# A change to a kernel

A Trainium2 kernel in Tile. Each change is traced through the code before it is run; then its result is given, and at the end why.

## The inputs

From the reference program:

~~~python
D_MODEL = 1024
BATCH = 1
SEQ = 128
DEPTH = 2
DEC_BATCH = 1
DEC_SEQ = 256
PAST_LEN = 128
GRID_W = 64
Q_BLOCK = 128
D_FF = 2816
N_MOD = 9
EPS = 1e-6
ROPE_BASE = 10000.0
A_HEADS = 6
A_KV_HEADS = 2
A_HEAD_DIM = 64
B_HEADS = 4
B_KEY_DIM = 32
B_VAL_DIM = 64
B_GATE_RANK = 16
B_GATE_TAU = 16.0
B_CHUNK = 64
C_HEADS = 4
C_QK_DIM = 48
C_VAL_DIM = 2 * C_QK_DIM
A_WIDTH = A_HEADS * A_HEAD_DIM
B_WIDTH = B_HEADS * B_VAL_DIM
C_WIDTH = C_HEADS * C_VAL_DIM
MIX_WIDTH = A_WIDTH + B_WIDTH + C_WIDTH
PROJ_SPLITS = (A_WIDTH, A_KV_HEADS * A_HEAD_DIM, A_KV_HEADS * A_HEAD_DIM,
               B_HEADS * B_KEY_DIM, B_HEADS * B_KEY_DIM, B_WIDTH, 2 * B_GATE_RANK, B_WIDTH,
               2 * C_HEADS * C_QK_DIM, 2 * C_HEADS * C_QK_DIM, C_WIDTH)
PROJ_WIDTH = sum(PROJ_SPLITS)
kernel_name = 'hybrid_dit_prefix_ctx_step'
~~~

The reference program's inputs, by name, type and shape:

~~~text
x_prompt: float32 [1, 128, 1024]
x_sample: float32 [1, 256, 1024]
c: float32 [1, 1024]
cache_a_k: float32 [1, 2, 128, 2, 64]
cache_a_v: float32 [1, 2, 128, 2, 64]
cache_c_k: float32 [1, 2, 128, 4, 96]
cache_c_v: float32 [1, 2, 128, 4, 96]
state_gla: float32 [1, 2, 2, 4, 32, 64]
c_ctx: float32 [1024]
w_ada: float32 [2, 1024, 9216]
b_ada: float32 [2, 9216]
g_norm: float32 [2, 3, 1024]
w_ffn_gate: float32 [2, 2, 1024, 2816]
w_ffn_up: float32 [2, 2, 1024, 2816]
w_ffn_down: float32 [2, 2, 2816, 1024]
w_in: float32 [2, 1024, 2592]
g_a_q: float32 [2, 64]
g_a_k: float32 [2, 64]
w_gla_up: float32 [2, 2, 16, 128]
b_gla: float32 [2, 2, 128]
g_gla: float32 [2, 64]
g_c_q: float32 [2, 2, 48]
g_c_k: float32 [2, 2, 48]
lam_c: float32 [2, 4, 48]
g_c_out: float32 [2, 96]
w_out: float32 [2, 1024, 1024]
~~~

## The kernel

This version passes the check below. Parts that the changes do not touch are left out, as marked.

~~~python
import math
from contextlib import ExitStack
import numpy as np
import concourse.bass as bass
import concourse.tile as tile
from concourse import mybir
F32 = mybir.dt.float32
F32R = mybir.dt.float32r
I32 = mybir.dt.int32
U8 = mybir.dt.uint8
AF = mybir.ActivationFunctionType
ALU = mybir.AluOpType
AX = mybir.AxisListType
PSUM = bass.MemoryType.PSUM
P = 128
D = 1024
KT = 8
SEQ = 128
LAT = 256
T = SEQ + LAT
DEPTH = 2
FF = 2816
MF = FF // P
GRID_W = 64
EPS = 1e-6
LAM_INIT = [0.8 - 0.6 * math.exp(-0.3 * l) for l in range(DEPTH)]
A_PERM = (0, 3, 1, 4, 2, 5)
LEVELS = (64, 32, 16, 8, 4, 2, 1)
TAU = 16.0
DK = 32 ** -0.5
WCOL = 1024
K_ID, K_ONE, K_2I, K_BON, K_MSK = 0, 128, 256, 320, 448
K_CA = K_MSK
K_SA = K_CA + 128
K_CC = K_SA + 128
K_SC = K_CC + 96
K_END = K_SC + 96
S_C, S_BADA, S_GN, S_BG, S_GG, S_GCO = 0, 16, 160, 208, 212, 214
S_GV = 216
S_END = S_GV + 2 * 320
TW = T + 2
NRAW = 5
NADA = 4
NS = 2
N512 = 7
DCH = ((0, 8), (8, 16), (16, 22))
NHP = 18
NPR = 4
NPT = 3
ADA = (((2, 3, 4, 5, 6, 7), 19, 17, 0, 22), ((8, 9, 10, 11, 12), 16, 20, 3, 21), ((13, 14, 15, 16), 8, 20, 3, 21), ((17,), 0, 20, 3, 21))
PMM = (1, 1, 1, 0, 1, 0, 0, 0, 0, 1, 0, 0, 0, 0, 0, 0)
BC = ((0, 1), (1, 1), (2, 1), (0, 2))
SPL = 4
NRM = (0, 1)
HV = (1, 1, 1, 1, 1, 1, 1, 1)
ORDER = (
    ("ha br bq hb bk wq bv lg rq de wk st L0 rk L1 cx wa wv L2 c0 L3 c1 L4 c2 ra L5 L6 n0 s0 c3 n1 p0a ax "
     "s1 p0b p1a go o0 p1b p2a o1 p2b o2").split(),
    ("br ha hb bq bk bv lg L0 wq rq wk de L1 st rk L2 wa cx wv L3 c0 ra L4 c1 c2 L5 c3 n0 L6 p0a p0b ax "
     "p1a o0 go s0 p1b p2a p2b o1 n1 s1 o2").split(),
)
KORD = (
    ("c0 c1 c2 c3 b0 b1 a0 a1 a2").split(),
    ("a0 b0 b1 c0 c1 a1 c2 c3 a2").split(),
)
def build(tc, ins, outs):
    nc = tc.nc
    ctx = ExitStack()
    with ctx:
        _build(ctx, tc, nc, ins, outs)
def _build(ctx, tc, nc, I, O):
    V, S, G, PE = nc.vector, nc.scalar, nc.gpsimd, nc.tensor
    const = ctx.enter_context(tc.tile_pool(name="const", bufs=1))
    xp = ctx.enter_context(tc.tile_pool(name="xp", bufs=1))
    hp = ctx.enter_context(tc.tile_pool(name="hp", bufs=NHP))
    wp = ctx.enter_context(tc.tile_pool(name="wp", bufs=1))
    np_ = ctx.enter_context(tc.tile_pool(name="nrm", bufs=1))
    ps_mm = ctx.enter_context(tc.tile_pool(name="psm", bufs=3, space=PSUM))
    ps_ax = ctx.enter_context(tc.tile_pool(name="psx", bufs=3, space=PSUM))
    ps_ad = ctx.enter_context(tc.tile_pool(name="psa", bufs=1, space=PSUM))
    turn = {"mm": 0, "ax": 0, "own": {"mm": ("both",), "ax": ()}}
    def bank(pool, tag):
        own = turn["own"][tag]
        i = turn[tag] % (3 + len(own))
        turn[tag] += 1
        if i < 3:
            return pool.tile([P, 512], F32, tag=tag, name=tag)
        return ps_ad.tile([P, 512], F32, tag=own[i - 3], name=own[i - 3])
    def mmps():
        return bank(ps_mm, "mm")
    def axps():
        return bank(ps_ax, "ax")
    sp = const.tile([P, S_END], F32, name="sp")
    cc = const.tile([P, 16], F32, name="cc")
    nc.sync.dma_start(out=cc, in_=I["sp"][:, S_C:S_C + 16])
    csil = const.tile([P, KT, 32], F32, name="csil")
    V.memset(csil, 0.0)
    S.activation(out=csil[:, :, 0:2], in_=cc.rearrange("p (k c) -> p k c", c=2), func=AF.Silu)
    cst = const.tile([P, K_END], F32, name="cst")
    msk = const.tile([P, 6, 64], U8, name="msk")
    nlam = const.tile([P, DEPTH], F32, name="nlam")
    x = [xp.tile([P, T], F32, name=f"x{k}") for k in range(KT)]
# ... lines 103 to 105 left out
    two_i = cst[:, K_2I:K_2I + 64]
    def load_consts(i):
        for t, n, c in ((sp, "sp", S_GV), (cst, "cst", K_BON)):
            cols = slice(c, None) if i else slice(0, c)
            nc.sync.dma_start(out=t[:, cols], in_=I[n][:, cols])
    def load_consts2(w):
# ... lines 112 to 119 left out
        V.tensor_tensor(out=lv[:, :, 0, :], in0=lv[:, :, 0, :], in1=lv[:, :, 1, :], op=ALU.mult)
        lm = np_.tile([P, 4], F32, tag="lm", name="lm")
        V.tensor_reduce(out=lm, in_=lv[:, :, 0, :], axis=AX.X, op=ALU.add)
        S.activation(out=lm, in_=lm, func=AF.Exp)
# ... lines 124 to 128 left out
    mod = [const.tile([P, KT, 2], F32, name=f"mod{g}") for g in range(18)]
# ... lines 130 to 132 left out
    def ada_q(q, ks, pool):
        if ks[0] == 0:
            ada_state[q] = ps_ad.tile([P, 512], F32, tag="ada", name="ada")[:, :256]
        ps = ada_state[q]
        for i in ks:
            w = pool.tile([P, WCOL], F32, tag="araw", bufs=NADA, name="araw")
            nc.sync.dma_start(out=w, in_=I["w01"][q, i])
            for j in range(4):
                pi = PE.matmul(ps[32 * j:32 * j + 32, :], lhsT=csil[:, 2 * i + j // 2, :], rhs=w[:, 256 * j:256 * j + 256],
                               start=(i == 0), stop=(i == 3))
        return pi
    def ada_q_end(q):
        sb = ht()[:, :256]
        V.tensor_scalar(out=sb, in0=ada_state[q], scalar1=0.5, scalar2=None, op0=ALU.mult)
        tp = axps()
        sel = two_i.rearrange("p (m r) -> p m r", m=2)[:, :, 0:2]
        for c in range(2):
            pi = PE.matmul(tp[:, 4 * c:4 * c + 4].rearrange("p (m r) -> p m r", m=2), lhsT=sb[:, c * P:(c + 1) * P],
                           rhs=sel, start=True, stop=True)
        tv = tp[:, :8].rearrange("p (c m r) -> p c m r", c=2, m=2)
        for m in range(2):
            ada_vec(m, tv[:, :, m, :], 2 * q, 2 * q + 2)
        return pi
    def cond_rows(pool):
        cb = pool.tile([P, 2, WCOL], F32, tag="cb", name="cb")
        nc.sync.dma_start(out=cb, in_=I["cb"])
        S.activation(out=cb, in_=cb, func=AF.Silu)
        return cb
    def cond_rows_pe(pool):
        cb = pool.tile([P, 2, WCOL], F32, tag="cb", name="cb")
        on = np_.tile([P, P], F32R, tag="rstd", name="on")
        of = ht()[:, :P]
# ... lines 165 to 169 left out
        for c in range(2):
            cr.append(wp.tile([P, WCOL], F32, tag="wraw", bufs=NRAW, name="wraw").bitcast(F32R))
# ... lines 172 to 175 left out
        def bcast(i):
            c, w = i // 2, slice(512 * (i % 2), 512 * (i % 2) + 512)
            ps = axps()
            PE.matmul(ps, lhsT=on[0:64], rhs=cr[c][0:64, w], start=True, stop=True)
            S.activation(out=cb[:, c, w], in_=ps, func=AF.Silu)
        return cb, bcast
    class AdaStream:
        def __init__(self, plan, pool):
            ms, self.n1, self.s1, self.j0, self.j1 = plan
            self.todo = [(m, f) for m in ms for f in range(KT)]
            self.n0 = len(self.todo) - self.n1
            self.pool, self.cb = pool, None
            self.loaded, self.acc = [], None
        def up(self, s, v):
            self.step(self.n1 + int(self.n0 * max(0, self.s1 - 1 - s) / self.s1), v)
        def down(self, j, v):
            self.step(int(self.n1 * min(1, max(0, self.j1 - 1 - j) / (self.j1 - self.j0))), v)
        def step(self, left, v):
            with tc.issue_after(v.ins):
                for m, f, w in self.loaded:
                    self.add(m, f, w)
            self.loaded = []
            while len(self.todo) > left:
                self.load(*self.todo.pop(0))
        def load(self, m, f):
            if self.cb is None:
                self.cb = cond_rows(self.pool)
            w = self.pool.tile([P, WCOL], F32, tag="araw", bufs=NADA, name="araw")
            nc.sync.dma_start(out=w, in_=I["w_adat"][m // 9, m % 9, f])
            self.loaded.append((m, f, w))
        def add(self, m, f, w):
            if f == 0:
                self.acc = self.pool.tile([P, KT, 2], F32, tag="aacc", bufs=2, name="aacc")
            for c in range(2):
                junk = self.pool.tile([P, WCOL], F32, tag="junk", name="junk")
                V.scalar_tensor_tensor(out=junk, in0=w, scalar=1.0, in1=self.cb[:, c, :], op0=ALU.mult, op1=ALU.mult,
                                       accum_out=self.acc[:, f, c:c + 1])
            if f == KT - 1:
                ada_vec(m, self.acc, 0, KT)
    def ada_end(ms, ps, sb):
        np_ = 64 * len(ms)
        V.tensor_copy(sb[:np_], ps[:np_])
        tp = axps()
        for q in range(4):
            PE.transpose(tp[:, q * P:q * P + np_], sb[:np_, q * P:(q + 1) * P], ident[:np_, :np_])
        tv = tp.rearrange("p (q m h r) -> p m h q r", q=4, m=2, h=2)
        for j, m in enumerate(ms):
            for h in range(2):
                ada_vec(m, tv[:, j, h, :, 0:2], 4 * h, 4 * h + 4)
    def ada_vec(m, ps, k0, k1):
# ... lines 226 to 229 left out
        V.tensor_tensor(out=mod[m][:, ks, :], in0=ps,
                        in1=sp[:, b + k0:b + k1][:, :, None].to_broadcast([P, w, 2]), op=ALU.add)
        if mm % 3 == 1:
            if k0 == 0:
                aeff[l, n] = const.tile([P, KT, 2], F32, name=f"ae{l}{n}")
# ... lines 235 to 238 left out
        elif mm % 3 == 2:
            if n == 1:
                gate[l, n] = mod[m]
            else:
                if k0 == 0:
                    gate[l, n] = const.tile([P, KT, 2], F32, name=f"gt{l}{n}")
                V.tensor_scalar(out=gate[l, n][:, ks, :], in0=mod[m][:, ks, :], scalar1=0.5, scalar2=None, op0=ALU.mult)
    def shift(l, n):
        return mod[l * 9 + 3 * n]
    def load_split(src, cols=WCOL):
        raw = wp.tile([P, WCOL], F32, tag="wraw", bufs=NRAW, name="wraw")
        di = nc.sync.dma_start(out=raw[:, :cols] if len(src.shape) == 2 else
                               raw[:, :cols].rearrange("p (j c) -> p j c", j=src.shape[1]), in_=src)
        hi = wp.tile([P, WCOL], F32R, tag="whi", bufs=3, name="whi")
        lo = wp.tile([P, WCOL], F32R, tag="wlo", bufs=3, name="wlo")
        S.activation(out=hi[:, :cols], in_=raw[:, :cols], func=AF.Copy)
        vi = V.tensor_tensor(out=lo[:, :cols], in0=raw[:, :cols], in1=hi[:, :cols].bitcast(F32), op=ALU.subtract)
        return hi, lo, vi, di
    def mm3(ps, lh, ll, rh, rl, start, stop):
        PE.matmul(ps, lhsT=lh, rhs=rh, start=start, stop=False)
        PE.matmul(ps, lhsT=lh, rhs=rl, start=False, stop=False)
        return PE.matmul(ps, lhsT=ll, rhs=rh, start=False, stop=stop)
    def newton(pool, ss, n, scale, parts, tag):
        m = pool.tile([P, n], F32, tag=tag + "m", name="nm")[:parts]
        V.tensor_scalar(out=m, in0=ss, scalar1=scale, scalar2=EPS, op0=ALU.mult, op1=ALU.add)
        s = pool.tile([P, n], I32, tag=tag + "s", name="ns")[:parts]
        V.tensor_scalar(out=s, in0=m.bitcast(I32), scalar1=1, scalar2=None, op0=ALU.logical_shift_right)
        y = pool.tile([P, n], F32, tag=tag + "y", bufs=2, name="ny")[:parts]
        V.tensor_scalar(out=y.bitcast(I32), in0=s, scalar1=-1.0, scalar2=float(0x5f3759df), op0=ALU.mult, op1=ALU.add)
        mh = pool.tile([P, n], F32, tag=tag + "h", name="nh")[:parts]
        V.tensor_scalar(out=mh, in0=m, scalar1=-0.5, scalar2=None, op0=ALU.mult)
        for _ in range(3):
            a = pool.tile([P, n], F32, tag=tag + "a", name="na")[:parts]
            V.tensor_tensor(out=a, in0=y, in1=y, op=ALU.mult)
            V.tensor_tensor(out=a, in0=a, in1=mh, op=ALU.mult)
            y2 = pool.tile([P, n], F32, tag=tag + "y", bufs=2, name="ny")[:parts]
            V.scalar_tensor_tensor(out=y2, in0=a, scalar=1.5, in1=y, op0=ALU.add, op1=ALU.mult)
            y = y2
        return y
    def rsq_bcast(pool, srcs, cols, scale, parts, tag, t, r):
        n = len(srcs)
        nb = cols // 32
        for i, s in enumerate(srcs):
            V.transpose(out=t[:, i, :], in_=s)
        y = newton(pool, t.rearrange("p n (a b) -> p (n a) b", b=32)[:, :, 0], n * nb, scale, parts, tag)
        V.transpose(out=r.rearrange("p n (a b) -> p (n a) b", b=32),
                    in_=y[:, :, None].to_broadcast([parts, n * nb, 32]))
        return r
    def ht():
        return np_.tile([P, TW], F32, tag="ht", bufs=4, name="ht")
    def accum_sq(acc, k):
        if k == 0:
            S.activation(out=acc, in_=x[k], func=AF.Square)
        else:
            sq = ht()[:, :T]
            S.activation(out=sq, in_=x[k], func=AF.Square)
            V.tensor_tensor(out=acc, in0=acc, in1=sq, op=ALU.add)
    def new_acc():
        return np_.tile([P, T], F32, tag="acc", name="acc")
    GRP = ((0, SEQ, 0), (SEQ, T, 1))
    def h_pair(w):
        return [hp.tile([P, TW], F32R, tag="h", name="h")[:, :w] for _ in range(2)]
    def make_u(l, n, k):
        hi, lo = h_pair(TW)
        ae, sh = aeff[l, n][:, k, :], shift(l, n)[:, k, :]
        for a, b, c in GRP:
            ai = S.activation(out=hi[:, a:b], in_=x[k][:, a:b], func=AF.Copy, scale=ae[:, c:c + 1])
        G.tensor_copy(hi[:, T:TW], sh)
        for a, b, c in GRP:
            vi = V.scalar_tensor_tensor(out=lo[:, a:b], in0=x[k][:, a:b], scalar=ae[:, c:c + 1],
                                        in1=hi[:, a:b].bitcast(F32), op0=ALU.mult, op1=ALU.subtract)
        G.tensor_tensor(out=lo[:, T:TW], in0=sh, in1=hi[:, T:TW].bitcast(F32), op=ALU.subtract)
        return hi, lo, ai, vi
    def make_rstd(acc, ps=None):
        if ps is None:
            ps = axps()
        PE.matmul(ps[:, :T], lhsT=ones, rhs=acc, start=True, stop=True)
        t = ht()[:, :T]
        V.transpose(out=t, in_=ps[:, :T])
        y = newton(np_, t.rearrange("p (a b) -> p a b", b=32)[:, :, 0], T // 32, 1.0 / D, P, "n")
        r = np_.tile([P, T], F32, tag="rstd", name="rstd")
        V.transpose(out=r.rearrange("p (a b) -> p a b", b=32), in_=y[:, :, None].to_broadcast([P, T // 32, 32]))
        return r
    def make_h(l, n, k, r):
        t = ht()[:, :T]
        hi, lo = h_pair(T)
        ae, sh = aeff[l, n][:, k, :], shift(l, n)[:, k, :]
        if HV[k]:
            xr = ht()[:, :T]
            G.tensor_tensor(out=xr, in0=x[k], in1=r, op=ALU.mult)
            for a, b, c in GRP:
                S.activation(out=hi[:, a:b], in_=xr[:, a:b], func=AF.Identity, bias=sh[:, c:c + 1],
                             scale=ae[:, c:c + 1])
            if HV[k] == 1:
                for a, b, c in GRP:
                    V.tensor_scalar(out=t[:, a:b], in0=xr[:, a:b], scalar1=ae[:, c:c + 1], scalar2=sh[:, c:c + 1],
                                    op0=ALU.mult, op1=ALU.add)
            else:
                for a, b, c in GRP:
                    S.activation(out=t[:, a:b], in_=xr[:, a:b], func=AF.Identity, bias=sh[:, c:c + 1],
                                 scale=ae[:, c:c + 1])
            V.tensor_tensor(out=lo, in0=t, in1=hi.bitcast(F32), op=ALU.subtract)
            return hi, lo
        for a, b, c in GRP:
            V.scalar_tensor_tensor(out=t[:, a:b], in0=x[k][:, a:b], scalar=ae[:, c:c + 1], in1=r[:, a:b],
                                   op0=ALU.mult, op1=ALU.mult)
        for a, b, c in GRP:
            S.activation(out=hi[:, a:b], in_=t[:, a:b], func=AF.Identity, bias=sh[:, c:c + 1])
        for a, b, c in GRP:
            V.scalar_tensor_tensor(out=lo[:, a:b], in0=t[:, a:b], scalar=sh[:, c:c + 1],
                                   in1=hi[:, a:b].bitcast(F32), op0=ALU.add, op1=ALU.subtract)
        return hi, lo
    def bias_cols(ps, scale=1.0, parts=P):
        b = np_.tile([P, 2], F32, tag="bc", bufs=4, name="bc")[:parts]
        S.activation(out=b, in_=ps[:parts, T:TW], func=AF.Copy, scale=scale)
        return b
    def add_x(l, n, m, ps):
        for a, b, c in GRP:
            vi = V.scalar_tensor_tensor(out=x[m][:, a:b], in0=ps[:, a:b], scalar=gate[l, n][:, m, c:c + 1],
                                        in1=x[m][:, a:b], op0=ALU.mult, op1=ALU.add)
        return vi
    def end_tile(l, n, m, ps, acc, nxt, us):
        vi = add_x(l, n, m, ps)
        if nxt is None:
            nc.sync.dma_start(out=O["y"][m], in_=x[m])
        else:
            if us is not None:
                us.append(make_u(*nxt, m))
            accum_sq(acc, m)
        return vi
    def ffn(l, i, us, acc, nxt):
        n = 2 * i
        with tc.tile_pool(name=f"ffn{l}{i}", bufs=1) as fp:
# ... lines 372 to 374 left out
            def weights(m, hf=None):
                if hf is None:
                    return [load_split(I["wgu"][l, i, j, m]) for j in range(2)]
                w = load_split(I["wgu"][l, i, :, m].rearrange("j p c -> p j c")[:, :, 256 * hf:256 * hf + 256], 512)
                return [(w[0][:, 256 * j:256 * j + 256], w[1][:, 256 * j:256 * j + 256], w[2], w[3]) for j in range(2)]
            def gate_up(m, pgu, ws, k0=0, k1=KT, mix=False, mid=None):
                ks = range(k0, k1)
                for k, j in ([(k, j) for k in ks for j in range(2)] if mix else [(k, j) for j in range(2) for k in ks]):
                    c = slice((k - k0) * P, (k - k0 + 1) * P)
                    pi = mm3(pgu[j][:, :TW], ws[j][0][:, c], ws[j][1][:, c], us[k][0], us[k][1], k == 0, k == KT - 1)
                    if mid is not None and (k, j) == (k1 - 1, 0):
                        with tc.issue_after(pi.ins):
                            mid()
                return pi
            def swiglu(m, pgu, pi):
                pg, pu = pgu
                s = fp.tile([P, 512], F32, tag="s", bufs=2, name="s")[:, :T]
# ... lines 392 to 395 left out
                u = fp.tile([P, T], F32, tag="u", bufs=2, name="u")
# ... lines 397 to 401 left out
                hi = fp.tile([P, T], F32R, tag="a", bufs=2 * MF, name="ahi")
                S.activation(out=hi, in_=s, func=AF.Copy)
                lo = fp.tile([P, T], F32R, tag="a", bufs=2 * MF, name="alo")
# ... lines 405 to 407 left out
                if (l, i) == (0, 0) and m == 3:
                    sv["w"] = w2 = fp.tile([P, WCOL], F32, tag="araw", bufs=NADA, name="araw")
# ... lines 410 to 429 left out
                def head(q):
                    ws = weights(0, q)
                    xs = ((0, 1), (2, 3), (4, 5, 6, 7), ())[q]
                    for k in xs:
                        nc.sync.dma_start(out=x[k], in_=I["x"][k])
                    pi = ada_q_end(q)
                    for k in (2 * q, 2 * q + 1):
                        us.append(make_u(0, 0, k))
                    with tc.issue_after(us[-1][2].ins), tc.issue_after(us[-1][3].ins):
                        for k in xs:
                            accum_sq(acc, k)
                    return ws
# ... lines 442 to 481 left out
    def mixing(l, us, acc, nxt):
        turn["own"] = {"mm": (), "ax": ("both", "ada")}
        r_ = make_rstd(acc)
        with tc.tile_pool(name=f"mix{l}", bufs=1) as mp:
            def mt(shape, tag, bufs=1, dt=F32):
                return mp.tile(shape, dt, tag=tag, bufs=bufs, name=tag)
            def t512(n=512):
                return mt([P, 512], "t5", N512)[:, :n]
# ... lines 490 to 510 left out
            sbr = mt([P, 2, T], "sbr")
            def proj_t(i, dst, func, parts=P, scale=1.0):
                w = load_split(I["wit"][l, i])
                ps = mmps()
                for k in range(KT):
                    mm3(ps[:, :TW], w[0][:, k * P:(k + 1) * P], w[1][:, k * P:(k + 1) * P], us[k][0], us[k][1],
                        k == 0, k == KT - 1)
                t = t512(T)[:parts]
                V.tensor_tensor(out=t, in0=ps[:parts, :T], in1=r_[:parts], op=ALU.mult)
                bc = bias_cols(ps, scale, parts)
                for a, b, c in GRP:
                    S.activation(out=dst[:, a:b], in_=t[:, a:b], func=func, bias=bc[:, c:c + 1], scale=scale)
            def proj_m(name, n, kper):
                ps = [mmps()[:, :n] for _ in range(3)]
                for k0 in range(0, KT, kper):
                    w = load_split(I[name][l, k0 // kper], kper * n)
                    for k in range(k0, k0 + kper):
                        c = (k - k0) * n
                        for t in range(3):
                            tt = slice(t * P, (t + 1) * P)
                            mm3(ps[t], hs[k][0][:, tt], hs[k][1][:, tt], w[0][:, c:c + n], w[1][:, c:c + n],
                                k == 0, k == KT - 1)
                return ps
            def b_r():
                for i in range(2):
                    proj_t(2 + i, sbr[:, i, :], AF.Silu)
            c01 = [mt([P, 3, 129], f"c{d}") for d in range(2)]
            c0, c1 = c01
            it = 1.0 / TAU
            def decays():
                tc.keep_in_program_order(S.preload_act_table_set("natural_log_exp_and_others"))
                for d in range(2):
                    ps = axps()[:, :T]
                    PE.matmul(ps, lhsT=wup[:, d, :], rhs=bg, start=True, stop=True)
                    bias = sp[:, S_BG + 2 * l + d:S_BG + 2 * l + d + 1]
                    zb = mt([P, 2, T], "e", 3)
                    zb, ab = zb[:, 0, :], zb[:, 1, :]
                    S.activation(out=zb, in_=ps, func=AF.Identity, bias=bias)
                    S.activation(out=ab, in_=ps, func=AF.Abs, bias=bias)
                    S.activation(out=ab, in_=ab, func=AF.Exp, scale=-1.0)
                    S.activation(out=ab, in_=ab, func=AF.Ln, bias=1.0)
                    V.scalar_tensor_tensor(out=zb, in0=zb, scalar=0.0, in1=ab, op0=ALU.min, op1=ALU.subtract)
                    V.memset(c01[d][:, :, 0:1], 0.0)
                    for c in range(3):
                        z = zb[:, c * P:(c + 1) * P]
                        V.tensor_tensor_scan(out=c01[d][:, c, 1:129], data0=z, data1=z, initial=0.0,
                                             op0=ALU.add, op1=ALU.bypass)
            hs = []
            def norm_h(a, b):
                for k in range(a, b):
                    hs.append(make_h(l, 1, k, r_))
            def qk_norm(pss, parts, n, d):
# ... lines 563 to 565 left out
                for t, ps in enumerate(pss):
                    xg = t512()
                    for c, hn, gd, g in parts:
                        V.tensor_tensor(out=xg[:, c:c + hn * gd].rearrange("p (h d) -> p h d", h=hn),
                                        in0=ps[:, c:c + hn * gd].rearrange("p (h d) -> p h d", h=hn),
                                        in1=g[:, None, :].to_broadcast([P, hn, gd]), op=ALU.mult)
                    sq = t512(w)
                    S.activation(out=sq, in_=ps, func=AF.Square)
                    V.tensor_reduce(out=ss[:, t, :], in_=sq.rearrange("p (h d) -> p h d", h=n), axis=AX.X, op=ALU.add)
                    xs.append(xg[:, :w].rearrange("p (h d) -> p h d", h=n))
                y = newton(mp, ss.rearrange("p a b -> p (a b)"), 24, 1.0 / d, P, "q")
                return xs, [y[:, 8 * t:8 * t + 8][:, :, None].to_broadcast([P, n, d]) for t in range(3)]
            def rope(dst, src, n, d, t, ck, sk):
                m = d // 4
                cs = cst[:, ck + t * d:ck + (t + 1) * d]
                sn = cst[:, sk + t * d:sk + (t + 1) * d]
                r1 = t512(n * d).rearrange("p (h d) -> p h d", h=n)
                r2 = t512(n * d).rearrange("p (h d) -> p h d", h=n)
                G.tensor_tensor(out=r1, in0=src, in1=cs[:, None, :].to_broadcast([P, n, d]), op=ALU.mult)
                sv = src.rearrange("p h (f a m) -> p h f a m", f=2, a=2)
                rv = r2.rearrange("p h (f a m) -> p h f a m", f=2, a=2)
                nv = sn.rearrange("p (f a m) -> p f a m", f=2, a=2)
                for a in range(2):
                    V.tensor_tensor(out=rv[:, :, :, a, :], in0=sv[:, :, :, 1 - a, :],
                                    in1=nv[:, None, :, a, :].to_broadcast([P, n, 2, m]), op=ALU.mult)
                V.tensor_tensor(out=dst, in0=r1, in1=r2, op=ALU.add)
            def smax(ps):
                mx = mt([P, 1], "mx", 4)
                V.tensor_reduce(out=mx, in_=ps, axis=AX.X, op=ALU.max, negate=True)
                p = mt([P, T], "p", NPR)
                sm = mt([P, 1], "sm", 4)
                S.activation(out=p, in_=ps, func=AF.Exp, bias=mx, accum_out=sm)
                rs = mt([P, 1], "rs", 4)
                V.reciprocal(rs, sm)
                return p, rs
            def smax_x(ps, n, f=None):
# ... lines 602 to 613 left out
                return p
            def to_pt(p, n, dst):
                ps = (mmps if PMM[12] else axps)()
                for i in range(n):
                    pi = PE.transpose(ps[:, i * P:(i + 1) * P], p[:, i, :], ident)
                S.activation(out=dst, in_=ps[:, :n * P].rearrange("p (a b) -> p a b", a=n), func=AF.Copy)
                return pi
            ptx = mt([P, 2, 3, P], "ptx")
            def a_ctx(g):
                r = slice(64 * g, 64 * g + 64)
                ps = (mmps if PMM[11] else axps)()[:, :T].rearrange("p (a b) -> p a b", a=3)
                for i in range(3):
                    PE.matmul(ps[:, i, :], lhsT=qta[r, i, 0:P], rhs=ktx[r, :], start=True, stop=True)
                to_pt(smax_x(ps, 3), 3, ptx[:, g])
# ... lines 628 to 641 left out
            def a_out(i, pts):
# ... lines 643 to 651 left out
                hi = hp.tile([P, TW], F32R, tag="h", name="ohi")[:, :T]
                S.activation(out=hi, in_=po, func=AF.Copy)
                lo = hp.tile([P, TW], F32R, tag="h", name="olo")[:, :T]
# ... lines 655 to 657 left out
            def c_ctx():
                pr = []
                for m in range(2):
                    r = slice(64 * m, 64 * m + 64)
                    ps = (mmps if PMM[3] else axps)().rearrange("p (a b) -> p a b", a=4)
                    for h in range(4):
                        PE.matmul(ps[:, h, :], lhsT=qtc[r, h, 0:P], rhs=ktc[r, h, T:T + P], start=True, stop=True)
                    pr.append(smax_x(ps, 4, nl if m else None))
                V.tensor_tensor(out=pr[0], in0=pr[0], in1=pr[1], op=ALU.add)
                ptc_.append(mt([P, 2, 3, P], "ptx").rearrange("p a b c -> p (a b) c")[:, 0:4, :])
                to_pt(pr[0], 4, ptc_[0])
# ... lines 669 to 696 left out
            def c_first(j):
                cp[j] = mt([P, 2, T], "oc", 2)[:96], mt([P, 2, T], "pt", NPT)[:96], []
                c_next(j, 0)
            def c_next(j, i):
                oc, osq, pss = cp[j]
                c_head(2 * j + i, oc[:, i, :], osq[:, i, :], pss)
            def c_norm(j):
                oc, osq, pss = cp[j]
                r = rsq_bcast(mp, pss, T, 1.0 / 96, 96, "c", osq, osq)
                V.scalar_tensor_tensor(out=oc, in0=oc, scalar=gco[:96], in1=r, op0=ALU.mult, op1=ALU.mult)
            def c_split(j):
                oc = cp[j][0]
                for i in range(2):
                    hi = hp.tile([P, TW], F32R, tag="h", name="chi")[:96, :T]
                    S.activation(out=hi, in_=oc[:, i, :], func=AF.Copy)
                    lo = hp.tile([P, TW], F32R, tag="h", name="clo")[:96, :T]
                    V.tensor_tensor(out=lo, in0=oc[:, i, :], in1=hi.bitcast(F32), op=ALU.subtract)
                    moc.append((96, hi, lo))
# ... lines 715 to 718 left out
            def bv_proj():
                for t, ps in enumerate(proj_m("wbv", 288, 2)):
                    S.activation(out=bv[:, t, :], in_=ps[:, 0:256], func=AF.Copy)
                    if t == 0:
                        bt = t512(96).rearrange("p (t c) -> p t c", t=3)
                    S.activation(out=bt[:, t, :], in_=ps[:, 256:288], func=AF.Copy)
                ps = axps()[:32, :T]
                for t in range(3):
                    PE.transpose(ps[:, t * P:(t + 1) * P], bt[:, t, :], ident)
                S.activation(out=bg, in_=ps, func=AF.Copy)
# ... lines 729 to 747 left out
            def states():
# ... lines 749 to 761 left out
                for d in range(2):
                    V.scalar_tensor_tensor(out=st[:, d, :], in0=s0[:, d, :], scalar=dec[:, d:d + 1],
                                           in1=ps[:, (2 * d + 1) * 64:(2 * d + 2) * 64], op0=ALU.mult, op1=ALU.add)
            sd = [mt([P, 2, 3, 64], f"sd{i}") for i in range(2)]
            sc = [mt([P, 2, 3, P], f"sc{i}") for i in range(2)]
            def scores(q, k, h, cross):
                ps = (mmps if PMM[10] else axps)()[:, :192].rearrange("p (c t) -> p c t", c=3)
                r = slice(32 * h, 32 * h + 32)
                for c in range(3):
                    for f in range(2):
                        fq = 1 - f if cross else f
                        PE.matmul(ps[64 * f:64 * f + 64, c, :], lhsT=k[r, c * P + 64 * f:c * P + 64 * f + 64],
                                  rhs=q[r, c * P + 64 * fq:c * P + 64 * fq + 64], start=True, stop=True)
                return ps
            def gla_diag():
                for h in range(4):
                    ps = scores(qk[:, 0, :], qk[:, 1, :], h, False)
                    V.tensor_tensor(out=sd[h // 2][:, h % 2], in0=ps, in1=two_i[:, None, :].to_broadcast([P, 3, 64]),
                                    op=ALU.mult)
            def gla_level(li):
                s = LEVELS[li]
                e = mt([P, 2, T], "e", 3)
                nb = P // (2 * s)
                ev = e.rearrange("p a (c b h s) -> p a c b h s", c=3, b=nb, h=2)
                def cut(c, off):
                    return c[:, :, off:off + 128].rearrange("p c (b h s) -> p c b h s", b=nb, h=2)
                def mid(c):
                    return cut(c, 0)[:, :, :, 1, 0:1].to_broadcast([P, 3, nb, s])
                V.tensor_tensor(out=ev[:, 0, :, :, 1, :], in0=cut(c0, 1)[:, :, :, 1, :], in1=mid(c0), op=ALU.subtract)
                V.tensor_tensor(out=ev[:, 0, :, :, 0, :], in0=mid(c1), in1=cut(c1, 0)[:, :, :, 0, :], op=ALU.subtract)
                V.tensor_tensor(out=ev[:, 1, :, :, 0, :], in0=mid(c0), in1=cut(c0, 1)[:, :, :, 0, :], op=ALU.subtract)
                V.tensor_tensor(out=ev[:, 1, :, :, 1, :], in0=cut(c1, 0)[:, :, :, 1, :], in1=mid(c1), op=ALU.subtract)
                S.activation(out=e, in_=e, func=AF.Exp, scale=it)
                V.tensor_tensor(out=e, in0=e, in1=qk, op=ALU.mult)
                for h in range(4):
                    ps = scores(e[:, 0, :], e[:, 1, :], h, li == 0)
                    i, j = divmod(h, 2)
                    if li == 0:
                        for f in range(2):
                            r = slice(64 * f, 64 * f + 64)
                            S.activation(out=sc[i][r, j, :, 64 * (1 - f):64 * (2 - f)], in_=ps[r], func=AF.Copy)
                    else:
                        V.copy_predicated(out=sd[i][:, j], mask=msk[:, li - 1, None, :].to_broadcast([P, 3, 64]), data=ps)
                    if li == 6 and j == 1:
                        for f in range(2):
                            r = slice(64 * f, 64 * f + 64)
                            G.tensor_copy(sc[i][r, :, :, 64 * f:64 * f + 64], sd[i][r])
            mob = []
            def gla_out():
                ot = mt([P, 2, T], "e", 3)
                for i in range(2):
                    po = [(mmps if PMM[9] else axps)()[64 * j:64 * j + 64, :T] for j in range(2)]
                    for c in range(3):
                        for step in range(3 if c else 1):
# ... lines 816 to 841 left out
                for i in range(2):
                    hi = hp.tile([P, TW], F32R, tag="h", name="bhi")[:, :T]
                    lo = hp.tile([P, TW], F32R, tag="h", name="blo")[:, :T]
# ... lines 845 to 848 left out
            def a_proj():
                pa = proj_m("wa", 512, 2)
                sv["a"] = qk_norm(pa, ((0, 6, 64, gq[:, 0:64]), (384, 2, 64, gq[:, 64:128])), 8, 64)
            def a_rope():
                xa, ra = sv["a"]
                for t in range(3):
                    V.tensor_tensor(out=xa[t], in0=xa[t], in1=ra[t], op=ALU.mult)
                    if t:
                        xr = t512()
                        rope(xr.rearrange("p (h d) -> p h d", h=8), xa[t], 8, 64, t - 1, K_CA, K_SA)
                    else:
                        xr = xa[0].rearrange("p h d -> p (h d)")
                        nc.sync.dma_start(out=O["nak"][l], in_=xr[:, 384:512])
                    ps = (mmps if PMM[13] else axps)()
                    for i in range(4):
                        PE.transpose(ps[:, i * P:(i + 1) * P], xr[:, i * P:(i + 1) * P], ident)
                    S.activation(out=qta[:, :, t * P:(t + 1) * P],
                                 in_=ps[:, :384].rearrange("p (a b) -> p a b", a=3), func=AF.Copy)
                    kd = ktx if t == 0 else kta[:, (t - 1) * P:t * P]
                    S.activation(out=kd, in_=ps[:, 384:512], func=AF.Copy)
            def v_proj():
                pv = proj_m("wv", 512, 2)
                for t in range(3):
                    S.activation(out=av[:, t, :], in_=pv[t][:, 0:128], func=AF.Copy)
                    S.activation(out=cv[:, t, :], in_=pv[t][:, 128:512], func=AF.Copy)
                nc.sync.dma_start(out=O["nav"][l], in_=av[:, 0, :])
                nc.sync.dma_start(out=O["ncv"][l], in_=cv[:, 0, :])
            def c_proj(w):
                pc = proj_m(("wcq", "wck")[w], 384, 2)
                sv[w] = qk_norm(pc, ((0, 4, 96, gq[:, 128 + 96 * w:224 + 96 * w]),), 8, 48)
            def c_rope(w):
                xc, rc = sv[w]
                for t in range(3):
                    pad = t512().rearrange("p (a b) -> p a b", a=8)
                    G.memset(pad[:, :, 48:64], 0.0)
                    if t == 0:
                        V.tensor_tensor(out=pad[:, :, 0:48], in0=xc[t], in1=rc[t], op=ALU.mult)
                        if w == 1:
                            nc.sync.dma_start(out=O["nck"][l].rearrange("p (h d) -> p h d", h=8), in_=pad[:, :, 0:48])
                    else:
                        V.tensor_tensor(out=xc[t], in0=xc[t], in1=rc[t], op=ALU.mult)
                        rope(pad[:, :, 0:48], xc[t], 8, 48, t - 1, K_CC, K_SC)
                    ps = (mmps if PMM[13] else axps)()
                    for h in range(4):
                        PE.transpose(ps[:, h * P:(h + 1) * P], pad[:, 2 * h:2 * h + 2, :].rearrange("p a b -> p (a b)"),
                                     ident)
                    pv4 = ps.rearrange("p (h b) -> p h b", h=4)
# ... lines 896 to 900 left out
            def probs(i, g):
                sv.setdefault(("p", i), []).append(a_probs(i, g))
            def a_ctxs():
                a_ctx(0)
                a_ctx(1)
# ... lines 906 to 943 left out
_OUTS = {
# ... lines 945 to 947 left out
def _consts():
    f = np.float32
    c = np.zeros((P, K_END), f)
    msk = np.zeros((P, 6, 64), f)
# ... lines 952 to 955 left out
    c[:, K_2I:K_2I + 64] = 2 * np.tile(np.eye(64, dtype=f), (2, 1))
    i = np.arange(128)
    for li, s in enumerate(LEVELS[1:]):
# ... lines 959 to 971 left out
def _layout(a):
# ... lines 973 to 989 left out
    r["lam"] = np.tile(a["lam_c"].reshape(1, -1), (P, 1))
# ... lines 991 to 1007 left out
    aq = aq.reshape(DEPTH, D, 6, 64)[:, :, list(A_PERM)].reshape(DEPTH, D, 384)
    def mov(m, kper):
        n = m.shape[2]
        return ca(m.reshape(DEPTH, KT // kper, kper, P, n).transpose(0, 1, 3, 2, 4)).reshape(
            DEPTH, KT // kper, P, kper * n)
# ... lines 1013 to 1039 left out
def kernel(**inputs):
# ... lines 1041 to 1045 left out
    I = {k[3:]: nc.dram_tensor(k, v.shape, mybir.dt.from_np(v.dtype), kind="ExternalInput").ap()
         for k, v in arrays.items()}
    O = {k: nc.dram_tensor("out_" + k, s, F32, kind="ExternalOutput").ap() for k, s in _OUTS.items()}
# ... lines 1049 to 1059 left out
~~~

## The check

Each version is built for the chip and then run in the instruction-level simulator with its race detector on. The run must end, and the outputs must be finite and agree with the reference within bounds. A version can fail by a data race, a semaphore race, a deadlock, NaN or inf, wrong values, a read of memory that it has not written, or a refusal by the build. The simulator fills memory that was never written with NaN and refuses most reads of bytes that still belong to an earlier tile. Tile gives a tile its slot at its first write; tiles of one tag take their slots in the order in which the code first writes them, while other ready work may be reordered; a deadlock over slots is found when the kernel is built. The race detector takes semaphore waits and drains, with what follows from them, as order. Queue order serves between TensorE's matmuls and transposes, except in the row-tile case below; on another engine it does not order a compute instruction's write after an earlier compute instruction's read, whatever the distance. It also counts as data races, when nothing orders them, two engines on one PSUM bank and 32-partition quadrant, reads included; two matmuls from different row tiles of one tiling mode into one bank and quadrant; and two Pool instructions in which different Q7 cores both read or both write the same 16 partitions, the cores being counted from each operand's start partition. A wait on an engine's compute instruction covers its earlier compute instructions. Most reads of SBUF or PSUM bytes last written under another tensor's name are refused, padding included.

## Change 1, to the kernel above

~~~diff
--- before.py
+++ after.py
@@ -51,8 +51,8 @@
 PMM = (1, 1, 1, 0, 1, 0, 0, 0, 0, 1, 0, 0, 0, 0, 0, 0)
 BC = ((0, 1), (1, 1), (2, 1), (0, 2))
 SPL = 4
-NRM = (0, 1)
-HV = (1, 1, 1, 1, 1, 1, 1, 1)
+NRM = (1, 1)
+HV = (2, 2, 2, 2, 2, 2, 2, 2)
 ORDER = (
     ("ha br bq hb bk wq bv lg rq de wk st L0 rk L1 cx wa wv L2 c0 L3 c1 L4 c2 ra L5 L6 n0 s0 c3 n1 p0a ax "
      "s1 p0b p1a go o0 p1b p2a o1 p2b o2").split(),
@@ -245,14 +245,19 @@
                 V.tensor_scalar(out=gate[l, n][:, ks, :], in0=mod[m][:, ks, :], scalar1=0.5, scalar2=None, op0=ALU.mult)
     def shift(l, n):
         return mod[l * 9 + 3 * n]
-    def load_split(src, cols=WCOL):
+    def vtt(out, in0, in1, op):
+        return V.scalar_tensor_tensor(out=out, in0=in0, scalar=1.0, in1=in1, op0=ALU.mult, op1=op)
+    def load_split(src, cols=WCOL, pool=False):
         raw = wp.tile([P, WCOL], F32, tag="wraw", bufs=NRAW, name="wraw")
         di = nc.sync.dma_start(out=raw[:, :cols] if len(src.shape) == 2 else
                                raw[:, :cols].rearrange("p (j c) -> p j c", j=src.shape[1]), in_=src)
         hi = wp.tile([P, WCOL], F32R, tag="whi", bufs=3, name="whi")
         lo = wp.tile([P, WCOL], F32R, tag="wlo", bufs=3, name="wlo")
         S.activation(out=hi[:, :cols], in_=raw[:, :cols], func=AF.Copy)
-        vi = V.tensor_tensor(out=lo[:, :cols], in0=raw[:, :cols], in1=hi[:, :cols].bitcast(F32), op=ALU.subtract)
+        if pool:
+            vi = G.tensor_tensor(out=lo[:, :cols], in0=raw[:, :cols], in1=hi[:, :cols].bitcast(F32), op=ALU.subtract)
+        else:
+            vi = vtt(lo[:, :cols], raw[:, :cols], hi[:, :cols].bitcast(F32), ALU.subtract)
         return hi, lo, vi, di
     def mm3(ps, lh, ll, rh, rl, start, stop):
         PE.matmul(ps, lhsT=lh, rhs=rh, start=start, stop=False)
@@ -275,12 +280,24 @@
             V.scalar_tensor_tensor(out=y2, in0=a, scalar=1.5, in1=y, op0=ALU.add, op1=ALU.mult)
             y = y2
         return y
+    def rsq_act(pool, ss, n, scale, parts, tag):
+        mh = pool.tile([P, n], F32, tag=tag + "h", name="nh")[:parts]
+        V.tensor_scalar(out=mh, in0=ss, scalar1=-0.5 * scale, scalar2=-0.5 * EPS, op0=ALU.mult, op1=ALU.add)
+        y = pool.tile([P, n], F32, tag=tag + "y", bufs=2, name="ny")[:parts]
+        S.activation(out=y, in_=mh, func=AF.Ln, scale=-2.0)
+        S.activation(out=y, in_=y, func=AF.Exp, scale=-0.5)
+        a = pool.tile([P, n], F32, tag=tag + "a", name="na")[:parts]
+        V.tensor_tensor(out=a, in0=y, in1=y, op=ALU.mult)
+        V.tensor_tensor(out=a, in0=a, in1=mh, op=ALU.mult)
+        y2 = pool.tile([P, n], F32, tag=tag + "y", bufs=2, name="ny")[:parts]
+        V.scalar_tensor_tensor(out=y2, in0=a, scalar=1.5, in1=y, op0=ALU.add, op1=ALU.mult)
+        return y2
     def rsq_bcast(pool, srcs, cols, scale, parts, tag, t, r):
         n = len(srcs)
         nb = cols // 32
         for i, s in enumerate(srcs):
             V.transpose(out=t[:, i, :], in_=s)
-        y = newton(pool, t.rearrange("p n (a b) -> p (n a) b", b=32)[:, :, 0], n * nb, scale, parts, tag)
+        y = rsq_act(pool, t.rearrange("p n (a b) -> p (n a) b", b=32)[:, :, 0], n * nb, scale, parts, tag)
         V.transpose(out=r.rearrange("p n (a b) -> p (n a) b", b=32),
                     in_=y[:, :, None].to_broadcast([parts, n * nb, 32]))
         return r
@@ -326,6 +343,13 @@
         if HV[k]:
             xr = ht()[:, :T]
             G.tensor_tensor(out=xr, in0=x[k], in1=r, op=ALU.mult)
+            if HV[k] == 2:
+                for a, b, c in GRP:
+                    S.activation(out=t[:, a:b], in_=xr[:, a:b], func=AF.Identity, bias=sh[:, c:c + 1],
+                                 scale=ae[:, c:c + 1])
+                S.activation(out=hi, in_=t, func=AF.Copy)
+                vtt(lo, t, hi.bitcast(F32), ALU.subtract)
+                return hi, lo
             for a, b, c in GRP:
                 S.activation(out=hi[:, a:b], in_=xr[:, a:b], func=AF.Identity, bias=sh[:, c:c + 1],
                              scale=ae[:, c:c + 1])
@@ -333,10 +357,6 @@
                 for a, b, c in GRP:
                     V.tensor_scalar(out=t[:, a:b], in0=xr[:, a:b], scalar1=ae[:, c:c + 1], scalar2=sh[:, c:c + 1],
                                     op0=ALU.mult, op1=ALU.add)
-            else:
-                for a, b, c in GRP:
-                    S.activation(out=t[:, a:b], in_=xr[:, a:b], func=AF.Identity, bias=sh[:, c:c + 1],
-                                 scale=ae[:, c:c + 1])
             V.tensor_tensor(out=lo, in0=t, in1=hi.bitcast(F32), op=ALU.subtract)
             return hi, lo
         for a, b, c in GRP:
@@ -523,7 +543,7 @@
             def proj_m(name, n, kper):
                 ps = [mmps()[:, :n] for _ in range(3)]
                 for k0 in range(0, KT, kper):
-                    w = load_split(I[name][l, k0 // kper], kper * n)
+                    w = load_split(I[name][l, k0 // kper], kper * n, k0 // kper % 2 == 1)
                     for k in range(k0, k0 + kper):
                         c = (k - k0) * n
                         for t in range(3):
@@ -534,11 +554,11 @@
             def b_r():
                 for i in range(2):
                     proj_t(2 + i, sbr[:, i, :], AF.Silu)
+                tc.keep_in_program_order(S.preload_act_table_set("natural_log_exp_and_others"))
             c01 = [mt([P, 3, 129], f"c{d}") for d in range(2)]
             c0, c1 = c01
             it = 1.0 / TAU
             def decays():
-                tc.keep_in_program_order(S.preload_act_table_set("natural_log_exp_and_others"))
                 for d in range(2):
                     ps = axps()[:, :T]
                     PE.matmul(ps, lhsT=wup[:, d, :], rhs=bg, start=True, stop=True)
@@ -573,7 +593,7 @@
                     S.activation(out=sq, in_=ps, func=AF.Square)
                     V.tensor_reduce(out=ss[:, t, :], in_=sq.rearrange("p (h d) -> p h d", h=n), axis=AX.X, op=ALU.add)
                     xs.append(xg[:, :w].rearrange("p (h d) -> p h d", h=n))
-                y = newton(mp, ss.rearrange("p a b -> p (a b)"), 24, 1.0 / d, P, "q")
+                y = rsq_act(mp, ss.rearrange("p a b -> p (a b)"), 24, 1.0 / d, P, "q")
                 return xs, [y[:, 8 * t:8 * t + 8][:, :, None].to_broadcast([P, n, d]) for t in range(3)]
             def rope(dst, src, n, d, t, ck, sk):
                 m = d // 4
@@ -588,7 +608,7 @@
                 for a in range(2):
                     V.tensor_tensor(out=rv[:, :, :, a, :], in0=sv[:, :, :, 1 - a, :],
                                     in1=nv[:, None, :, a, :].to_broadcast([P, n, 2, m]), op=ALU.mult)
-                V.tensor_tensor(out=dst, in0=r1, in1=r2, op=ALU.add)
+                vtt(dst, r1, r2, ALU.add)
             def smax(ps):
                 mx = mt([P, 1], "mx", 4)
                 V.tensor_reduce(out=mx, in_=ps, axis=AX.X, op=ALU.max, negate=True)
@@ -764,20 +784,22 @@
                                            in1=ps[:, (2 * d + 1) * 64:(2 * d + 2) * 64], op0=ALU.mult, op1=ALU.add)
             sd = [mt([P, 2, 3, 64], f"sd{i}") for i in range(2)]
             sc = [mt([P, 2, 3, P], f"sc{i}") for i in range(2)]
-            def scores(q, k, h, cross):
-                ps = (mmps if PMM[10] else axps)()[:, :192].rearrange("p (c t) -> p c t", c=3)
-                r = slice(32 * h, 32 * h + 32)
-                for c in range(3):
-                    for f in range(2):
-                        fq = 1 - f if cross else f
-                        PE.matmul(ps[64 * f:64 * f + 64, c, :], lhsT=k[r, c * P + 64 * f:c * P + 64 * f + 64],
-                                  rhs=q[r, c * P + 64 * fq:c * P + 64 * fq + 64], start=True, stop=True)
+            def scores(q, k, i, cross):
+                ps = (mmps if PMM[10] else axps)()[:, :384].rearrange("p (c t) -> p c t", c=6)
+                for h in range(2 * i, 2 * i + 2):
+                    r = slice(32 * h, 32 * h + 32)
+                    for c in range(3):
+                        for f in range(2):
+                            fq = 1 - f if cross else f
+                            PE.matmul(ps[64 * f:64 * f + 64, 3 * (h % 2) + c, :],
+                                      lhsT=k[r, c * P + 64 * f:c * P + 64 * f + 64],
+                                      rhs=q[r, c * P + 64 * fq:c * P + 64 * fq + 64], start=True, stop=True)
                 return ps
             def gla_diag():
-                for h in range(4):
-                    ps = scores(qk[:, 0, :], qk[:, 1, :], h, False)
-                    V.tensor_tensor(out=sd[h // 2][:, h % 2], in0=ps, in1=two_i[:, None, :].to_broadcast([P, 3, 64]),
-                                    op=ALU.mult)
+                for i in range(2):
+                    ps = scores(qk[:, 0, :], qk[:, 1, :], i, False)
+                    V.tensor_tensor(out=sd[i].rearrange("p a c t -> p (a c) t"), in0=ps,
+                                    in1=two_i[:, None, :].to_broadcast([P, 6, 64]), op=ALU.mult)
             def gla_level(li):
                 s = LEVELS[li]
                 e = mt([P, 2, T], "e", 3)
@@ -787,22 +809,23 @@
                     return c[:, :, off:off + 128].rearrange("p c (b h s) -> p c b h s", b=nb, h=2)
                 def mid(c):
                     return cut(c, 0)[:, :, :, 1, 0:1].to_broadcast([P, 3, nb, s])
-                V.tensor_tensor(out=ev[:, 0, :, :, 1, :], in0=cut(c0, 1)[:, :, :, 1, :], in1=mid(c0), op=ALU.subtract)
-                V.tensor_tensor(out=ev[:, 0, :, :, 0, :], in0=mid(c1), in1=cut(c1, 0)[:, :, :, 0, :], op=ALU.subtract)
-                V.tensor_tensor(out=ev[:, 1, :, :, 0, :], in0=mid(c0), in1=cut(c0, 1)[:, :, :, 0, :], op=ALU.subtract)
-                V.tensor_tensor(out=ev[:, 1, :, :, 1, :], in0=cut(c1, 0)[:, :, :, 1, :], in1=mid(c1), op=ALU.subtract)
+                G.tensor_tensor(out=ev[:, 0, :, :, 1, :], in0=cut(c0, 1)[:, :, :, 1, :], in1=mid(c0), op=ALU.subtract)
+                G.tensor_tensor(out=ev[:, 0, :, :, 0, :], in0=mid(c1), in1=cut(c1, 0)[:, :, :, 0, :], op=ALU.subtract)
+                G.tensor_tensor(out=ev[:, 1, :, :, 0, :], in0=mid(c0), in1=cut(c0, 1)[:, :, :, 0, :], op=ALU.subtract)
+                G.tensor_tensor(out=ev[:, 1, :, :, 1, :], in0=cut(c1, 0)[:, :, :, 1, :], in1=mid(c1), op=ALU.subtract)
                 S.activation(out=e, in_=e, func=AF.Exp, scale=it)
-                V.tensor_tensor(out=e, in0=e, in1=qk, op=ALU.mult)
-                for h in range(4):
-                    ps = scores(e[:, 0, :], e[:, 1, :], h, li == 0)
-                    i, j = divmod(h, 2)
+                vtt(e, e, qk, ALU.mult)
+                for i in range(2):
+                    ps = scores(e[:, 0, :], e[:, 1, :], i, li == 0)
                     if li == 0:
                         for f in range(2):
                             r = slice(64 * f, 64 * f + 64)
-                            S.activation(out=sc[i][r, j, :, 64 * (1 - f):64 * (2 - f)], in_=ps[r], func=AF.Copy)
+                            S.activation(out=sc[i][r, :, :, 64 * (1 - f):64 * (2 - f)].rearrange("p a c t -> p (a c) t"),
+                                         in_=ps[r], func=AF.Copy)
                     else:
-                        V.copy_predicated(out=sd[i][:, j], mask=msk[:, li - 1, None, :].to_broadcast([P, 3, 64]), data=ps)
-                    if li == 6 and j == 1:
+                        V.copy_predicated(out=sd[i].rearrange("p a c t -> p (a c) t"),
+                                          mask=msk[:, li - 1, None, :].to_broadcast([P, 6, 64]), data=ps)
+                    if li == 6:
                         for f in range(2):
                             r = slice(64 * f, 64 * f + 64)
                             G.tensor_copy(sc[i][r, :, :, 64 * f:64 * f + 64], sd[i][r])
@@ -852,7 +875,7 @@
             def a_rope():
                 xa, ra = sv["a"]
                 for t in range(3):
-                    V.tensor_tensor(out=xa[t], in0=xa[t], in1=ra[t], op=ALU.mult)
+                    vtt(xa[t], xa[t], ra[t], ALU.mult)
                     if t:
                         xr = t512()
                         rope(xr.rearrange("p (h d) -> p h d", h=8), xa[t], 8, 64, t - 1, K_CA, K_SA)
@@ -886,7 +909,7 @@
                         if w == 1:
                             nc.sync.dma_start(out=O["nck"][l].rearrange("p (h d) -> p h d", h=8), in_=pad[:, :, 0:48])
                     else:
-                        V.tensor_tensor(out=xc[t], in0=xc[t], in1=rc[t], op=ALU.mult)
+                        vtt(xc[t], xc[t], rc[t], ALU.mult)
                         rope(pad[:, :, 0:48], xc[t], 8, 48, t - 1, K_CC, K_SC)
                     ps = (mmps if PMM[13] else axps)()
                     for h in range(4):
~~~

### Trace

1. The hunks, in order.
- Constants: `NRM` becomes (1, 1), `HV` all 2.
- `vtt` is new, `(in0 * 1.0) op in1` on VectorE. `load_split` gains `pool`, which writes the `wlo` tile on GpSimd.
- `rsq_act` is new: tags `h`, `y` (bufs 2) and `a`, ScalarE Ln and Exp, one Newton step. `rsq_bcast` calls it.
- `make_h` gains an `HV[k] == 2` branch on `ht` and `h` tiles, and the old `else` branch goes.
- `proj_m` passes `pool=True` for odd weight chunks.
- The table preload moves from `decays` to the end of `b_r`.
- `qk_norm` calls `rsq_act`. The last add of `rope` becomes `vtt`.
- `scores` fills 384 PSUM columns with two heads instead of 192 with one. `gla_diag` loops over pairs and writes `sd[i]` whole.
- `gla_level`: four subtracts into `e` move to GpSimd, the multiply becomes `vtt`, and the copies into `sc` and `sd` cover a pair.
- `a_rope` and `c_rope`: in-place multiplies become `vtt`.

2. `NRM` is used only in lines left out, so its effect cannot be traced and carries no weight here.

3. `vtt` and `load_split`. Multiplying by 1.0 is exact, so `raw - hi` keeps its value and operand order. With `kper = 2`, `k0` runs 0, 2, 4, 6, the chunk index runs 0 to 3, and chunks 1 and 3 use GpSimd. Can GpSimd reach the operands? `raw`, `hi` and `lo` all come from `wp`, an SBUF pool, span 128 partitions and start at partition 0, so each Q7 core keeps to its own 16 partitions. `raw` is written by the DMA and `hi` by `S.activation(out=hi[:, :cols], ...)`, over the same `:cols`, and Tile draws both waits from those accesses. Whether GpSimd may write a float32r output, the Trainium skill does not say. The printed `make_u` has `G.tensor_tensor(out=lo[:, T:TW], ...)` into an `F32R` tile with the same dtypes and op, so only the width (up to 1024 columns) is new.

4. `rsq_act` values. With m = scale·ss + EPS, `mh` = −0.5·m. Ln with `scale=-2.0` gives ln m, and Exp with `scale=-0.5` gives m^(−1/2). Then y2 = (y²·mh + 1.5)·y, the same Newton step as before. Can Ln see zero or a negative? `ss` holds sums of squares, so m ≥ 1e-6 and the result is finite. A start error ε becomes about 1.5·ε²; 400 ULP on exp, about 5e-5, falls to about 4e-9. Slots: tag `y` has two tiles, `y` and `y2`, against `bufs=2`, while `h` and `a` have one each. In `qk_norm` the returned `y2` lives until the rope stage. In ORDER[0], `wq` takes slots 0 and 1, and `rq` reads slot 1. `wk` follows `rq`, `wa` follows `rk`, so every reuse comes after its reader in program order. ORDER[1] also has `wq rq wk ... rk ... wa`. No slot cycle forms.

5. `make_h`. ScalarE writes `t[:, 0:128]` and `t[:, 128:384]` from `xr`, which covers all T = 384 columns before `S.activation(out=hi, in_=t, ...)` reads them. First writes now run `xr`, then `t`; two `ht` tiles are live out of 4 slots. `hi` is written before `lo`, which reads it. The removed `else` ran only when `HV[k]` was neither 0 nor 1, a case that now returns earlier, so no needed wait leaves with it.

6. The preload. Its ScalarE neighbours are now the Silu activations of `b_r` before it and the `make_h` Identity and Copy activations after it. It touches no tile. In both orders `br` precedes `wq`, the first Ln in the mixing stage. How the builder treats a later change of set is not printed.

7. `scores`, run by hand for i = 0. One tile is taken, `ps = axps()` since `PMM[10]` is 0. It is `[P, 512]` fp32, 2048 bytes per partition, exactly one bank. Columns used: 6 × 64 = 384, 1536 bytes.
- h = 0: `r = slice(0, 32)`, blocks 0 to 2, columns 0–191. f = 0 writes partitions 0–63 (quadrants 0, 1), and f = 1 writes 64–127 (quadrants 2, 3).
- h = 1: `r = slice(32, 64)`, blocks 3 to 5, columns 192–383, the same partitions.
- i = 1: h = 2 with rows 64–95 and h = 3 with rows 96–127, again in one tile.

Every column is written once with `start=True`. A later start clears bits, not data, so the values survive and nothing unwritten is read.

8. Which array tiles do these matmuls use? The Trainium skill, "TensorE: Matmul & The Clock Gate", states that the row position comes from the operands' start partition in SBUF and the column position from the output's start partition. `lhsT=k[r, ...]` is 32 partitions by 64 columns, so every matmul here is in the same 32×64 mode. Head 0 is row tile 0, and head 1 is row tile 32. The two matmuls with h = 0, c = 2, f = 0 and h = 1, c = 0, f = 0 are two instructions apart and write quadrants 0 and 1 of one bank from different row tiles. The Trainium skill, "PSUM — Partial Sum Buffer", states that different row tiles cannot use one bank at the same time, that software must synchronise them, and that the collision was measured for one bank and quadrant.

What orders the pair? Before the change each `h` called `axps()` anew, so each row tile had its own live tile and bank. Now the allocation sits outside `for h in range(2 * i, 2 * i + 2)`. The column ranges are disjoint, so there is no data dependence. Tile gives two TensorE instructions on one bank queue order only, and the check does not accept queue order across row tiles. The loop holds no drain, wait or reader between the heads: the reader of `ps` comes after `return ps`. Could an incidental wait cover it? All twelve matmuls read the same `q` and `k` tiles, and a wait on their producer says nothing of head 0's matmuls completing. The pair is unordered on every call.

9. Readers of `ps`. `sd[i]` is `[P, 2, 3, 64]`, and `(a c)` gives index 3a + c, matching `3 * (h % 2) + c`. For `sc[i]`, `[P, 2, 3, 128]`, the step of a is 384 = 3 × 128 and the step of c is 128, so the merge is regular after the 64-column slice. Each VectorE reader takes one PSUM input. `li == 6` copies once per pair, after the predicated copy, as `j == 1` did. Indices agree throughout.

10. GpSimd subtracts. `c0`, `c1` and `e` are SBUF tiles from partition 0 over 128 partitions, so cores do not cross. The four writes cover a ∈ {0, 1} × h ∈ {0, 1}, all of `e`, before the Exp reads it. Operands have free dims c, b, s, three at most. Whether GpSimd accepts the zero-step `mid` view in either input, the Trainium skill does not say; this stays a small risk at build.

11. `vtt` on views. `vtt(e, e, qk, ...)` has free dims 2 × 384. `xa[t]`, `ra[t]`, `r1`, `r2` and `pad[:, :, 0:48]` have two free dims, h and d. All are in SBUF at partition 0 with an immediate scalar, so the two inputs start in the same quadrant. In-place use reads and writes the same elements.

12. Weighing. A build refusal of the new GpSimd or `vtt` operands would come first, but no printed rule supports one. Numeric drift from `rsq_act` is negligible. The certain fault is in step 8: the first `scores` call issues matmuls from row tiles 0 and 32 into one PSUM bank and quadrant with only queue order between them. The forecast is that the build succeeds and the race detector reports that pair as a PSUM bank conflict.

Verdict before the run: it fails with a data race (chance of passing: 6 in 100).

### Result

The version failed with a data race.

~~~text
PsumBankConflict: PSUM bank conflict (core 0): PE WRITE(ax_4016) and the earlier PE WRITE(ax_4016) both use PSUM bank 3, partitions 0-31, and nothing orders them: the earlier instruction is PE instruction #2000 and engine PE is only synchronized with PE instructions through #1937. PSUM collision: two Tensor Engine matmuls from different row tiles (stationary operands at SBUF partitions 0 and 32, tiling mode 32x64) write the same PSUM bank quadrant (partitions 0-63 and 0-63) without ordering. The PE array runs different row tiles of one tiling mode concurrently; on trn2 this is NRT error 1004 (PSUM_COLLISION) at 4 or more fp32 columns per matmul and silently wrong sums at 1-2 columns.
Prior Instruction I-4021 :  PE Matmult out=[dt.float32@ax_4016_set+128:[[512, 64], [1, 64]]] in=[dt.float32@qk_3312_set+256:[[768, 32], [1, 64]], dt.float32@qk_3312_set+640:[[768, 32], [1, 64]]] start_tensor_calc=True stop_tensor_calc=True tile_size=(32, 64) tile_position=(0, 0) 
Current Instruction I-4023 :  PE Matmult out=[dt.float32@ax_4016_set+192:[[512, 64], [1, 64]]] in=[dt.float32@qk_3312_set+24576:[[768, 32], [1, 64]], dt.float32@qk_3312_set+24960:[[768, 32], [1, 64]]] start_tensor_calc=True stop_tensor_calc=True tile_size=(32, 64) tile_position=(32, 0) 
~~~

## Trying a fix

Step 8 already found this fault. The message's PE writes to `ax_4016`, bank 3, at +128 and +192 columns are head 0's last block and head 1's first block, from row tiles 0 and 32 of mode 32x64, with PE synchronized only through #1937. One bank per head is needed; a pair cannot share one.

~~~diff
--- before.py
+++ after.py
@@ -785,20 +785,18 @@
             sd = [mt([P, 2, 3, 64], f"sd{i}") for i in range(2)]
             sc = [mt([P, 2, 3, P], f"sc{i}") for i in range(2)]
-            def scores(q, k, i, cross):
-                ps = (mmps if PMM[10] else axps)()[:, :384].rearrange("p (c t) -> p c t", c=6)
-                for h in range(2 * i, 2 * i + 2):
-                    r = slice(32 * h, 32 * h + 32)
-                    for c in range(3):
-                        for f in range(2):
-                            fq = 1 - f if cross else f
-                            PE.matmul(ps[64 * f:64 * f + 64, 3 * (h % 2) + c, :],
-                                      lhsT=k[r, c * P + 64 * f:c * P + 64 * f + 64],
-                                      rhs=q[r, c * P + 64 * fq:c * P + 64 * fq + 64], start=True, stop=True)
+            def scores(q, k, h, cross):
+                ps = (mmps if PMM[10] else axps)()[:, :192].rearrange("p (c t) -> p c t", c=3)
+                r = slice(32 * h, 32 * h + 32)
+                for c in range(3):
+                    for f in range(2):
+                        fq = 1 - f if cross else f
+                        PE.matmul(ps[64 * f:64 * f + 64, c, :], lhsT=k[r, c * P + 64 * f:c * P + 64 * f + 64],
+                                  rhs=q[r, c * P + 64 * fq:c * P + 64 * fq + 64], start=True, stop=True)
                 return ps
             def gla_diag():
-                for i in range(2):
-                    ps = scores(qk[:, 0, :], qk[:, 1, :], i, False)
-                    V.tensor_tensor(out=sd[i].rearrange("p a c t -> p (a c) t"), in0=ps,
-                                    in1=two_i[:, None, :].to_broadcast([P, 6, 64]), op=ALU.mult)
+                for h in range(4):
+                    ps = scores(qk[:, 0, :], qk[:, 1, :], h, False)
+                    V.tensor_tensor(out=sd[h // 2][:, h % 2], in0=ps, in1=two_i[:, None, :].to_broadcast([P, 3, 64]),
+                                    op=ALU.mult)
             def gla_level(li):
                 s = LEVELS[li]
@@ -816,15 +814,14 @@
                 S.activation(out=e, in_=e, func=AF.Exp, scale=it)
                 vtt(e, e, qk, ALU.mult)
-                for i in range(2):
-                    ps = scores(e[:, 0, :], e[:, 1, :], i, li == 0)
+                for h in range(4):
+                    ps = scores(e[:, 0, :], e[:, 1, :], h, li == 0)
+                    i, j = divmod(h, 2)
                     if li == 0:
                         for f in range(2):
                             r = slice(64 * f, 64 * f + 64)
-                            S.activation(out=sc[i][r, :, :, 64 * (1 - f):64 * (2 - f)].rearrange("p a c t -> p (a c) t"),
-                                         in_=ps[r], func=AF.Copy)
+                            S.activation(out=sc[i][r, j, :, 64 * (1 - f):64 * (2 - f)], in_=ps[r], func=AF.Copy)
                     else:
-                        V.copy_predicated(out=sd[i].rearrange("p a c t -> p (a c) t"),
-                                          mask=msk[:, li - 1, None, :].to_broadcast([P, 6, 64]), data=ps)
-                    if li == 6:
+                        V.copy_predicated(out=sd[i][:, j], mask=msk[:, li - 1, None, :].to_broadcast([P, 3, 64]), data=ps)
+                    if li == 6 and j == 1:
                         for f in range(2):
                             r = slice(64 * f, 64 * f + 64)
~~~

Each head again takes its own live PSUM tile, so row tiles 0, 32, 64 and 96 never share a bank without a reader's wait between them. The bank rotation and readers match the passing kernel. The GpSimd subtracts, `vtt`, `rsq_act` and the preload stay. The run stopped early, so a later fault may show: a Pool core overlap with the half-partition copies into `sc`, or something in left-out lines. A pass is likelier. Chance of passing: 77 in 100.

The patched version passed the check.

The run confirms the repair in the simulator; the patched version was not run on a chip. It cures the fault: each head's matmuls have their own bank. It gives up the paired `scores` tile with its paired multiply, ScalarE copies and predicated copies; the rest of the change stays. "a pair cannot share one" is too strong: a real wait between the two heads would also do.

## Why change 1 failed

The Trainium skill, "PSUM — Partial Sum Buffer", gives the deciding rule: different row tiles may not write one bank and quadrant at the same time, and software must synchronise them. Disjoint columns and queue order do not help. Before the change, each head's own call of `scores` took a fresh tile, hence its own bank. A chip would be harmed too: at 64 fp32 columns per matmul, error 1004.

The trace in hindsight. Step 8 decided it, naming the very pair reported. Step 6 is wrong in two details that did not bear on the result, reading the stage names by their functions (the table that maps them is left out). In ORDER[0] the stage after `br` is `bq`, not a `make_h` stage. In ORDER[1] `L0` precedes `wq`, and `gla_level` reads the `c0` and `c1` that `decays` writes, so the Ln in `decays` comes before the one in `wq`. Step 2 rested on left-out lines for `NRM`; step 6 left the builder's table handling open; step 3 leaned partly on `make_u` for the float32r output. The build accepted the GpSimd float32r write (step 3), the broadcast `mid` view (step 10) and the `vtt` views (step 11). The patched version keeps these, `NRM`, the preload and `rsq_act`, so together they pass the check. No second fault showed.

To carry over. When a change packs several small matmuls of one tiling mode into one PSUM tile, compare the SBUF start partitions of their operands: if they differ, they are different row tiles, and each needs its own bank or quadrant, or a wait on the earlier row tile's matmuls or an explicit drain between them, even when the columns are disjoint.
